# A change to a kernel

A Trainium2 kernel in raw Bass. Each change is traced through the code before it is run; then its result is given, and at the end why.

## The inputs

From the reference program:

~~~python
D_MODEL = 1024
BATCH = 1
SEQ = 512
DEPTH = 1
CHUNK = 64
HEAD_DIM = 64
N_HEADS_FOX = 8
N_HEADS_CHUNK = 8
WIDTH_FOX = N_HEADS_FOX * HEAD_DIM
WIDTH_CHUNK = N_HEADS_CHUNK * HEAD_DIM
LEFT_CHUNKS = 8
BAND_CHUNKS = LEFT_CHUNKS + 1
REL_CLIP = 128
Q_BLOCK = 128
D_FF = 2816
CONV_WIDTH = 3
LN_EPS = 1e-5
N_MOD = 6
PROJ_SIZES = (WIDTH_FOX, WIDTH_FOX, WIDTH_FOX, N_HEADS_FOX,
              WIDTH_CHUNK, WIDTH_CHUNK, WIDTH_CHUNK, D_MODEL, D_MODEL)
PROJ_COLS = sum(PROJ_SIZES)
DEPTH_2 = 2
N_MIXERS = 2
N_META = 16
N_HEADS = 16
QK_NOPE_DIM = 64
QK_ROPE_DIM = 32
QK_HEAD_DIM = QK_NOPE_DIM + QK_ROPE_DIM
V_HEAD_DIM = 64
Q_LORA_RANK = 384
KV_LORA_RANK = 256
ROPE_THETA = 10000.0
POOL_WINDOWS = (2, 4, 8, 16)
N_POOL_GROUPS = len(POOL_WINDOWS)
POOL_GROUP_DIM = D_MODEL // N_POOL_GROUPS
NORM_EPS = 1e-6
N_MLA_LAYERS = len(range(0, DEPTH_2, N_MIXERS))
N_POOL_LAYERS = DEPTH_2 - N_MLA_LAYERS
_drawn_inputs = setup_inputs
def setup_inputs(seed=0):
    out = dict(first_inputs(seed))
    for name, value in second_inputs(seed + 1).items():
        if name != "x":
            out[name + "_2"] = value
    return out
def setup_inputs(seed=0):
    import zlib
    import numpy as np
    out = dict(_drawn_inputs(seed))
    spreads = {}
    factors = {'rel_bias': 2.98, 'conv_b': 5.038, 'b_ada': 2.886, 'ffn_conv_b_2': 5.217}
    for name, (base, spread) in spreads.items():
        noise = np.random.default_rng([zlib.crc32(name.encode()), seed]).standard_normal(out[name].shape)
        drawn = base * np.exp(spread * noise) if base else spread * noise
        out[name] = __import__('jax').numpy.asarray(drawn.astype(out[name].dtype))
    for name, factor in factors.items():
        out[name] = (out[name] * factor).astype(out[name].dtype)
    return out
~~~

## The kernel

This version passes the check below. Parts that the changes do not touch are left out, as marked.

~~~python
from contextlib import ExitStack
import concourse.bass as bass
from concourse import mybir
P = 128
D = 1024
KD = D // P
S1 = 512
META = 16
S2 = S1 + META
H1 = 8
H2 = 16
FF = 2816
# ... lines 13 to 19 left out
BLK = 1024
C_PAD = P - META
SHIFT = 16
RING = 4
# ... lines 24 to 29 left out
ds = bass.ds
# ... lines 31 to 36 left out
DOWN_ROWS = (1,) * (24 - KF) + (2,) * (KF - 12)
BLK0, _n = {}, 0
for _name, _b, _t in STAGES:
    BLK0[_name] = _n
    _n += _b * _t
# ... lines 42 to 48 stand in the diff
    "uv": [(5, 0, 0), (5, 1, 0)], "wo": [(4, 3, 0)],
    "up_b": [(4, 3, 0)], "down_b": [(4, 11, 0)], "pool": [(4, 0, 0), (4, 1, 0)], "up_c": [(4, 3, 0)],
    "down_c": [(4, 11, 0)],
}
NB = {name: b for name, b, _ in STAGES}
FULL0, FREE0, _f, _u = {}, {}, 0, [0, 0, 0, 0]
TAILS = {"wo": (1, 4), "down_b": (1, 4), "pool": (0, 8), "down_c": (1, 4)}
TAIL_N = {name: j for j, name in enumerate(TAILS)}
TAIL0 = {name: sum(n for _, n in list(TAILS.values())[:j]) for name, j in TAIL_N.items()}
def tiles_in(name, k, before=None):
# ... lines 59 to 87 left out
VEC, _v = {}, 0
for _name, _w in [("c", 8), ("b_ada", 48), ("ln1_g", 8), ("ln1_b", 8), ("ln2_g", 8), ("ln2_b", 8),
                  ("b_f", 1), ("qk_scale", 4), ("rel_far", 8), ("sel", 8),
                  ("mix_pre", 16), ("mix_post", 16), ("ffn_pre", 16), ("ffn_post", 16),
                  ("q_norm", 3), ("kv_norm", 2), ("pool_scale", 8), ("eps", 2),
                  ("cnt", 64), ("conv", 3 * 4 * 2 * KF)]:
    VEC[_name] = _v
    _v += _w
# ... lines 96 to 101 stand in the diff
            return ctx.enter_context(nc.sbuf_tensor(name, [P, cols], dt))
        def region(*tensors):
            with ExitStack() as over:
                return [over.enter_context(nc.sbuf_tensor(n, [P, c], dt)) for n, c, dt in tensors]
        def sem(name):
            return ctx.enter_context(nc.semaphore(name))
        X = sb("X", KD * S2)
        (PT_hi, PT_lo) = region(("PT_hi", 2 * 4 * 256, F32R), ("PT_lo", 2 * 4 * 256, F32R))
        w_raw = sb("w_raw", RING * BLK)
        w_hi = sb("w_hi", RING * BLK, F32R)
        w_lo = sb("w_lo", RING * BLK, F32R)
        (work_r,) = region(("work_r", 4 * S2, F32R))
        work = sb("work", 4 * S2)
        RS = sb("RS", S2)
        vec = sb("vec", NVEC)
        mod = sb("mod", 48)
        modp = sb("modp", 48)
        ident = sb("ident", P)
        ones = sb("ones", P)
# ... lines 121 to 124 left out
        cond = sb("cond", 8)
        small = sb("small", 12)
        (m_out,) = region(("m_out", KD * S2, F32))
        v_raw2, kr = region(("v_raw2", 5 * D, F32), ("kr", S2, F32))
        (_, sqx) = region(("over_H_hi", KD * S2, F32), ("sqx", KD * S2, F32))
# ... lines 130 to 136 stand in the diff
            ("rel_raw", 2 * 256, F32), ("rel_hi", 2 * 2 * 256, F32R), ("rel_lo", 2 * 2 * 256, F32R),
            ("q_hi", S1, F32R), ("q_lo", S1, F32R), ("k_hi", 2 * S1, F32R), ("k_lo", 2 * S1, F32R),
            ("sel_bf", 8 * P, BF16), ("F_bf", S1, BF16), ("F_tmp", S1, BF16))
        (O_split, mg_hi, mg_lo, gate, acc) = region(
            ("O_split", SHIFT + 16 * S1, F32R), ("mg_hi", KD * S1, F32R), ("mg_lo", KD * S1, F32R),
# ... lines 142 to 150 left out
        (OQ_lo, OK_hi) = region(("OQ_lo", H2 * S2 - SHIFT, F32R), ("OK_hi", SHIFT + KD * S2, F32R))
        (pool_s, pool_o, pool_c) = region(
            ("pool_s", (KD + 20) * PADDED, F32), ("pool_o", KD * S2, F32), ("pool_c", KD * 16, F32))
        PS = ctx.enter_context(nc.psum_tensor("PS", [P, 4, 2 * 512], F32))
        w_in = [sem(f"w_in{i}") for i in range(RING)]
        w_hi_ok, w_lo_ok = sem("w_hi_ok"), sem("w_lo_ok")
# ... lines 157 to 166 stand in the diff
        x4_ok = sem("x4_ok")
        xr_ok = sem("xr_ok")
        x_ok = sem("x_ok")
        t_ok, t_hi, h_ok = sem("t_ok"), sem("t_hi"), sem("h_ok")
        f_z, f_ln, f_ok = sem("f_z"), sem("f_ln"), sem("f_ok")
        zero_ok = sem("zero_ok")
        q_ok = sem("q_ok")
        rw_ok, rq_ok = sem("rw_ok"), sem("rq_ok")
        kr_ok, rope_hi, rope_lo = sem("kr_ok"), sem("rope_hi"), sem("rope_lo")
        vh_ok = sem("vh_ok")
        kh_ok, kl_ok, qh_ok, ql_ok = sem("kh_ok"), sem("kl_ok"), sem("qh_ok"), sem("ql_ok")
        rel_in, rel_ok, rh_ok, rl_ok = sem("rel_in"), sem("rel_ok"), sem("rh_ok"), sem("rl_ok")
        s1_full, nmax1_ok, p1_ok, pn1_ok = sem("s1_full"), sem("nmax1_ok"), sem("p1_ok"), sem("pn1_ok")
        pt1_full, pt1_hi, pt1_lo, pv1_done = sem("pt1_full"), sem("pt1_hi"), sem("pt1_lo"), sem("pv1_done")
        o1_hi, o1_lo = sem("o1_hi"), sem("o1_lo")
        stg_hi, stg_lo = sem("stg_hi"), sem("stg_lo")
        s_full, nmax_ok = sem("s_full"), sem("nmax_ok")
        p_ok, pn_ok = sem("p_ok"), sem("pn_ok")
        pt_full, pt_hi, pt_lo = sem("pt_full"), sem("pt_hi"), sem("pt_lo")
        pv_done = sem("pv_done")
        o_hi, o_lo = sem("o_hi"), sem("o_lo")
        a_ok, mh_ok, ml_ok = sem("a_ok"), sem("mh_ok"), sem("ml_ok")
        y_ok, s_ok, mid_ok, midh_ok, midl_ok = (sem(s) for s in ("y_ok", "s_ok", "mid_ok", "midh_ok", "midl_ok"))
        out_done = sem("out_done")
        def halves(name):
            return sem(name + "_a"), sem(name + "_b")
        tail_ok, sqm_ok, sum_ok = halves("tail_ok"), halves("sqm_ok"), halves("sum_ok")
        mo_a = sem("mo_a")
# ... lines 195 to 198 left out
        pad_ok, gp_step = sem("pad_ok"), sem("gp_step")
        def x1(k):
            return X[:, k * S2 + META:(k + 1) * S2]
        def ht(t, k, n=S1):
            return t[:, k * S2:k * S2 + n]
# ... lines 204 to 209 left out
        def pooled(e, chain, ks, s, t_ok):
# ... lines 211 to 218 left out
            while step < w:
                for k in ks:
                    n = KD + POOL_SUM0[k] + i
                    chain.wait(back)
# ... lines 223 to 226 left out
            for k in ks:
                o, c = pool_o[:, k * S2:(k + 1) * S2], pool_c[:, k * 16:k * 16 + 16]
                chain.wait(back)
                if s:
                    e.scalar_tensor_tensor(o[:, a:b], padded(at[k], a, b), 1.0 / w, padded(k, a, b), ALU.mult,
                                           ALU.subtract).then_inc(t_ok, 1)
# ... lines 233 to 243 left out
        def v1(name, i):
            c = VEC[name]
            if isinstance(i, int):
                return vec[:, c + i:c + i + 1]
            return vec[:, ds(i + c, 1)]
        def wtile(t, slot, kk, m, cols=4):
            o = slot * BLK + (kk * cols + m) * P
            return t[:, o:o + P]
        def psum1(k):
            return PS[:, k, 0:S1]
# ... lines 254 to 257 left out
        def wait_tile(eng, name, bi, i, g=0):
            n, end, _ = BATCH[name][bi]
            if i == n - 1:
                eng.wait_ge(w_used, g * NB[name] + (BLK0[name] + end + 1 + RING))
            else:
                per = sum(x[0] - 1 for x in BATCH[name])
                own = sum(x[0] - 1 for x in BATCH[name][:bi])
                eng.wait_ge(full, g * per + (FULL0[name] + own + i + 1))
        def wait_out(eng, name, bi, i, g=0):
# ... lines 267 to 285 left out
        class Chain:
            def __init__(self, eng, s):
                self.eng, self.s, self.base, self.k, self.g, self.per = eng, s, 0, 0, None, 0
            def done(self, ins):
                ins.then_inc(self.s, 1)
                self.k += 1
            def wait(self, back=0):
                n = self.base + self.k - back
                self.eng.wait_ge(self.s, n if self.g is None else self.g * self.per + n)
# ... lines 295 to 299 left out
        def over_pairs(eng, pairs, U, step, chain=None, per=0):
# ... lines 301 to 350 left out
        def o_psum1(par):
            return PS[64 * par:64 * par + 64, 3, par * S1:par * S1 + S1]
        def o_part1(p, par, lo):
            o = SHIFT + ((p // FOX1) * 8 + 4 * lo + p % FOX1) * S1
            return O_split[64 * par:64 * par + 64, o:o + S1]
# ... lines 356 to 394 stand in the diff
            sp.wait_ge(pv1_done, 4 * PAIRS1)
            n1 = n0 + -n0 % 4
            for n in range(n0, n1):
                load_w(n, n % 4)
            with sp.Fori(0, (NSTREAM - n1) // 4) as g:
                for j in range(4):
                    load_w(g * 4 + (n1 + j), j)
            for n in range(NSTREAM - NSTREAM % 4, NSTREAM):
                load_w(n, n % 4)
            for s in range(2):
                a, b = max(META, HALVES[s][0]), HALVES[s][1]
                for k in range(KD):
                    sp.wait_ge(xh_ok[s], TAIL_N["down_c"] * KD + k + 1)
                    sp.dma_start(yT[k][:, a - META:b - META], X[:, k * S2 + a:k * S2 + b]).then_inc(out_done, 16)
            sp.wait_ge(out_done, 2 * 16 * KD)
        @block.tensor
        def _(pe):
            cnt_ = {"sq": 0, "norm": 0}
            pe.sem_inc(w_used, RING)
            pe.sem_inc(pt_full, 2)
            pe.sem_inc(pv_done, 2)
            def spans(T):
                return [(0, S1, 0)] if T == S1 else [(0, HALF2, COL2), (HALF2, S2, COL2)]
            def mm3(out, w_h, w_l, x_h, x_l, cuts, start, stop):
                last = None
                for i, (w, x) in enumerate(((w_l, x_h), (w_h, x_l), (w_h, x_h))):
                    for a, b, c0 in cuts:
                        last = pe.matmul(out[:, c0 + a:c0 + b], w, x[:, a:b], start=start and i == 0,
                                         stop=stop and i == 2)
                return last
            def begin(name, batch, i, g):
                pe.wait_ge(free[(BATCH[name][batch][2] + i) % 4], free_before(name, batch, i, g) + 1)
            def batch(name, bi, g, n, blocks, tiles, kks, cols, x, T, h_ready=None):
                done = 0
                for bi_, b in enumerate(blocks):
                    slot = (BLK0[name] + b) % RING
                    kk = kks[bi_] if isinstance(kks, tuple) else kks
                    pe.wait_ge(w_lo_ok, n + (b + 1 + RING))
                    for m in range(tiles):
                        if bi_ == 0:
                            begin(name, bi, m, g)
                        for k in range(kk):
                            kt = done + k
# ... lines 438 to 445 stand in the diff
                    last.then_inc(w_used, 1)
                    done += kk
            def norm(n, T, ready, mean, src, four=0):
# ... lines 449 to 456 stand in the diff
                        for a, b, c0 in spans(T):
                            last = pe.matmul(PS[:, 1, c0 + a:c0 + b], ones[:, :], x[:, a:b],
                                             start=k == first, stop=k == n - 1)
                    last.then_inc(n_mean, 1)
                if cnt_["norm"]:
                    pe.wait_ge(n_rs, cnt_["norm"])
                cnt_["norm"] += 1
                for k in range(n):
                    cnt_["sq"] += 1
                    pe.wait_ge(n_sq, cnt_["sq"])
                    for a, b, c0 in spans(T):
                        square = ht(work, k % (4 if mean else 2), T)
                        last = pe.matmul(PS[:, 0, c0 + a:c0 + b], ones[:, :], square[:, a:b],
                                         start=k == 0, stop=k == n - 1)
                    last.then_inc(n_sq_used, 1)
            def hx(T):
                return lambda k: (ht(H_hi, k, T), ht(H_lo, k, T))
            def attention1():
                def scores(n):
# ... lines 476 to 485 left out
                    for j, (l, r) in enumerate(((q_lo, kh), (q_hi, kl), (q_hi, kh))):
                        for par in range(2):
                            rows = slice(64 * par, 64 * par + 64)
                            pe.matmul(scores1(n, par)[:, 0:w], l[rows, qs], r[rows, 0:w], start=j == 0, stop=False,
                                      skip_group_check=True)
                    for par in range(2):
                        out = scores1(n, par)
                        if p < FOX1:
                            o = (2 * p + par) * P
                            pe.matmul(out[:, 0:w], sel_bf[:, o:o + P], F_bf[:, 0:w], start=False, stop=False,
                                      skip_group_check=True)
                        else:
                            lo = 0 if i else P
                            for t in (rel_lo, rel_hi):
                                pe.matmul(out[:, (i - 1) * QB + lo:(i + 1) * QB], ident_r[:, :],
                                          rel_part1(t, p, par)[:, lo:256], start=False, stop=False,
                                          skip_group_check=True)
                    mask = causal_bf if p < FOX1 else chunk_bf
                    for par in range(2):
                        last = pe.matmul(scores1(n, par)[:, qs], ident_bf[:, :], mask[:, :], start=False, stop=True,
                                         skip_group_check=True)
# ... lines 507 to 550 left out
            def attention2():
# ... lines 552 to 555 left out
                def scores(p, t):
# ... lines 557 to 568 left out
                    pe.matmul(out[0:qn, c0 + q0:c0 + ke], ident_bf[:, 0:qn], causal_bf[:, 0:ke - q0],
                              start=False, stop=True, skip_group_check=True).then_inc(s_full, 1)
                def turn_over(p, w):
# ... lines 572 to 576 left out
                    for j in range(i + 1):
                        k0, kn = keys[j]
# ... lines 579 to 603 left out
                def step(p, t, first, last):
# ... lines 605 to 610 left out
                    if t == nq + 1:
                        outputs(p, 0, True)
                    elif t == 1 and not first:
                        outputs(p - 1, 1, True)
                    turn_over(p, t)
# ... lines 616 to 630 stand in the diff
            with pe.Fori(0, 4) as g:
                batch("qk", 0, g, g * 4 + BLK0["qk"], range(4), 4, 2, 4, hx(S1), S1, (h_ok, 0))
                ada_turn(g + 2)
            with pe.Fori(0, 2) as g:
                for b in range(4):
                    slot = (BLK0["v"] + b) % RING
                    pe.wait_ge(w_lo_ok, g * 4 + (BLK0["v"] + b + 1 + RING))
                    for t in range(4):
                        if b == 0:
                            begin("v", 0, t, g)
                        for k in range(2):
                            kt = b * 2 + k
                            wr = slice(slot * BLK + k * 512, slot * BLK + k * 512 + 512)
                            hs = slice(kt * S2 + t * P, kt * S2 + t * P + P)
                            for j, (l, r) in enumerate(((H_lo, w_hi), (H_hi, w_lo), (H_hi, w_hi))):
                                last = pe.matmul(PS[:, t, 0:512], l[:, hs], r[:, wr],
                                                 start=kt == 0 and j == 0, stop=kt == 7 and j == 2)
                        if b == 3 and t < 3:
# ... lines 649 to 654 stand in the diff
            def ox(kind):
                o = SHIFT + (0 if kind == "fox" else 8) * S1
                return lambda k: (O_split[:, o + k * S1:o + (k + 1) * S1],
                                  O_split[:, o + (4 + k) * S1:o + (5 + k) * S1])
# ... lines 659 to 678 left out
            def half_block(n, s, rows, k0, x, start, stop, begin_tile=None, told=0, teller=None, h_wait=None):
                slot = n % RING
                w_ready(n)
                for m in range(4):
                    if begin_tile is not None:
                        begin_tile(m)
                    for k in range(rows):
                        if m == 0 and h_wait is not None:
                            h_wait(k0 + k)
                        xh, xl = x(k0 + k)
# ... lines 689 to 693 left out
            def bank_free(name, slot, s):
                wait_half_out(pe, name, s, TAILS[name][1] - 4 + slot)
# ... lines 696 to 712 left out
            def tail(name, x, rows):
# ... lines 714 to 716 left out
                if nb > 4:
                    done = 0
                    for b in range(nb - 4):
                        slot = (n0 + b) % RING
                        w_ready(n0 + b)
                        for m in range(4):
                            if b == 0:
                                begin(name, 0, m, 1)
                            for k in range(rows[b]):
                                xh, xl = x(done + k)
# ... lines 727 to 730 left out
                for s in range(2):
                    done = r0
                    for b in range(nb - 4, nb):
                        first, final = b == 0, b == nb - 1
                        last = half_block(n0 + b, s, rows[b], done, x, first, final,
                                          begin_tile=(lambda m: begin(name, 0, m, 1)) if first else None,
                                          told=(4 - s) * final, teller=tail_ok[s])
# ... lines 738 to 758 left out
            def pool_half(s):
                for b in range(2):
                    n = BLK0["pool"] + b
                    slot = n % RING
                    w_ready(n)
                    for m in range(4):
# ... lines 765 to 774 left out
                        for k in range(2):
# ... lines 776 to 780 left out
                            xh, xl = hx(S2)(kt)
# ... lines 782 to 803 left out
            with pe.Fori(0, 2) as g:
                for b in range(4):
                    slot = (BLK0["uq"] + b) % RING
                    pe.wait_ge(w_lo_ok, g * 4 + (BLK0["uq"] + b + 1 + RING))
                    for j in range(2):
                        m = (2 * b + j) % 4
                        begin("uq", b, j, g)
                        for k in range(3):
                            pe.wait_ge(h_ok, 24 + k + 1)
                            xh, xl = cx(0)(k)
# ... lines 814 to 817 left out
            for b in range(2):
                slot = (BLK0["uk"] + b) % RING
                pe.wait_ge(w_lo_ok, BLK0["uk"] + b + 1 + RING)
                for m in range(4):
                    begin("uk", b, m, 0)
                    for k in range(2):
                        xh, xl = cx(3)(k)
# ... lines 825 to 829 left out
            for b in range(2):
                slot = (BLK0["uv"] + b) % RING
# ... lines 832 to 875 left out
        def _(gp):
# ... lines 877 to 960 left out
            def pooled_gp(s):
# ... lines 962 to 975 left out
                two, four = KD + POOL_SUM0[2], KD + POOL_SUM0[2] + 1
# ... lines 977 to 1019 left out
        def _(act_):
            cnt_ = {"sq": 0, "xc": 0, "ln": 0, "t": 0, "four": 0}
# ... lines 1022 to 1027 left out
            def upper(name, b, g=0):
                n = BLK0[name] + b
                slot = n % RING
                per = NB[name]
                act_.wait_ge(w_in[slot], g * (16 * per // RING) + 16 * (n // RING + 1))
                act_.wait_ge(w_used, g * per + (n + 1))
                o = slice(slot * BLK, (slot + 1) * BLK)
                copy(w_hi[:, o], w_raw[:, o]).then_inc(w_hi_ok, 1)
# ... lines 1036 to 1046 left out
            def loop(name, turns, take=None, per=0):
                with act_.Fori(0, turns) as g:
                    chain.turn(g, per)
                    stage(name, g, None if take is None else lambda bi: take(g, bi))
                chain.end(turns)
            def norm(n, T, eps, src, ready, mean=False):
                if cnt_["t"]:
                    act_.wait_ge(h_ok, cnt_["t"])
                bufs = 4 if mean else 2
                for k in range(n):
                    if mean:
                        cnt_["xc"] += 1
                        act_.wait_ge(n_xc, cnt_["xc"])
                    else:
                        ready(k)
                    if k >= bufs:
                        act_.wait_ge(n_sq_used, cnt_["sq"] + 1 - bufs)
                    act_.activation(ht(work, k % bufs, T), src(k), ACT.Square).then_inc(n_sq, 1)
                    cnt_["sq"] += 1
                deviation(n, T, eps)
# ... lines 1067 to 1094 left out
            def take_half(name, s, tiles=range(4), scale=None):
                four = TAILS[name][1] == 4
# ... lines 1097 to 1127 left out
            def split(n, T, hi, scale=None, shift=None):
                for k in range(n):
                    cnt_["t"] += 1
                    act_.wait_ge(t_ok, cnt_["t"])
                    if scale is not None:
                        w = ht(work, k % 2, T)
                        chain.done(act_.activation(w, w, ACT.Identity, bias=mod[:, shift * 8 + k:shift * 8 + k + 1],
                                                   scale=modp[:, scale * 8 + k:scale * 8 + k + 1]))
                        chain.wait()
                    copy(hi(k), ht(work, k % 2, T)).then_inc(t_hi, 1)
# ... lines 1138 to 1156 left out
            def attention1():
                def exps(n, par):
# ... lines 1159 to 1162 left out
                    act_.activation(p_buf1(n, par), scores1(n, par)[:, 0:keys_to1(n)], ACT.Exp,
                                    bias=small[:, c:c + 1], accum_out=small[:, 4 + c:5 + c]).then_inc(p1_ok, 1)
# ... lines 1165 to 1200 left out
            def attention2():
# ... lines 1202 to 1217 left out
                def weights(p, w):
# ... lines 1219 to 1227 left out
                    copy(PT2_hi[:, :].rearrange("p (j t) -> p j t", t=T)[:, 0:nj, q0:q0 + qn],
                         PS[:, 2, po:po + nj * qn].rearrange("p (j t) -> p j t", t=qn)).then_inc(pt_hi, 1)
                def take_out(p):
                    act_.wait_ge(pv_done, p * 4 + 6)
                    copy(OK_hi[:, ds(p * S2 + SHIFT, S2)], PS[:, 3, 256:256 + S2]).then_inc(o_hi, 1)
# ... lines 1233 to 1252 left out
            def ffn(up, down, T, layer, mid0):
                def take(g, _):
                    act_.wait_ge(midl_ok, g * 2 + (mid0 + 1))
                    for m in range(4):
                        wait_tile(act_, up, 0, m, g)
                        c = layer * 8 * KF + 4 * m
                        act_.activation(ht(work, m, T), psumT(m, T), ACT.Identity,
                                        bias=v1("conv", g * 16 + (c + 3)), scale=v1("conv", g * 16 + (c + 2)))\
# ... lines 1261 to 1264 left out
                    for j in range(2):
                        act_.wait_ge(mid_ok, g * 2 + (mid0 + j + 1))
                        copy(mid_hi[:, ds((g * 2 + j) * S2, T)], ht(work, 2 * j + 1, T)).then_inc(midh_ok, 1)
                loop(up, 11, take)
                log_and_exp()
                if T == S1:
                    loop(down, 2)
# ... lines 1272 to 1284 stand in the diff
                                           ACT.Exp, scale=-1.0))
                chain.wait()
                act_.activation(work[0:8, 3 * S2:3 * S2 + S1], work[0:8, 3 * S2:3 * S2 + S1],
                                ACT.Ln, bias=1.0).then_inc(f_ln, 1)
# ... lines 1289 to 1294 stand in the diff
            def take_v(g, _):
                for m in range(4):
                    wait_tile(act_, "v", 0, m, g)
                    copy(V_hi[:, ds(g * 512 + m * D, 512)], psum1(m)).then_inc(vh_ok, 1)
            loop("v", 2, take_v)
            attention1()
            def take_merge(g, bi):
                for m in range(4):
# ... lines 1303 to 1310 left out
                    if bi == 3:
                        act_.wait_ge(a_ok, g * 4 + (4 + m + 1))
                        copy(mg_hi[:, ds((g * 4 + m) * S1, S1)], acc[:, m * S1:(m + 1) * S1]).then_inc(mh_ok, 1)
            loop("merge", 2, take_merge)
            log_and_exp()
            loop("out", 2)
            norm(KD, S1, 0, x1, None, True)
            affine("ln1_g", "ln1_b", 0)
            norm(KD, S1, 0, lambda k: ht(XC, k), None, True)
            split(KD, S1, lambda k: ht(H_hi, k), 4, 3)
            ffn("up_a", "down_a", S1, 0, 0)
            norm(KD, S1, 0, x1, None, True)
            affine("ln2_g", "ln2_b", KD)
# ... lines 1324 to 1330 stand in the diff
            split(KD, S2, lambda k: ht(H_hi, k, S2))
            stage("dqkv")
            norm(3, S2, 1, lambda k: ht(Q2, k, S2), lambda k: wait_out(act_, "dqkv", 0, k))
            split(3, S2, lambda k: ht(c_hi, k, S2))
            norm(2, S2, 1, lambda k: ht(Q2, 3 + k, S2),
                 lambda k: wait_out(act_, "dqkv", k, 3 if k == 0 else 0))
            split(2, S2, lambda k: ht(c_hi, 3 + k, S2))
# ... lines 1338 to 1350 left out
            for k in range(4):
                act_.wait_ge(free[k], FREE0["wo"][k] + 1)
# ... lines 1353 to 1413 left out
            root(1, 7)
        @block.vector
        def _(v):
            cnt_ = {"r0": 0, "mean": 0, "hi": 0}
# ... lines 1418 to 1424 stand in the diff
            v.sem_inc(a_ok, 4)
            v.sem_inc(ml_ok, 4)
            def loop(turns, per, body):
                with v.Fori(0, turns) as g:
                    chain.turn(g, per)
                    body(g)
                chain.end(turns)
            def less_mean(n, T, src, xc):
                cnt_["mean"] += 1
                v.wait_ge(n_mean, cnt_["mean"])
# ... lines 1435 to 1437 left out
            def norm(n, T, eps, src=None, xc=None):
                if xc is not None:
                    less_mean(n, T, src, xc)
                cnt_["r0"] += 1
                a, b, r0 = ht(work, 0, T), ht(work, 1, T), ht(work, 3, T)
                rs = RS[:, 0:T]
                v.wait_ge(n_ln, cnt_["r0"])
                chain.done(v.tensor_scalar(b, psumT(0, T), 1.0 / (n * P), eps, ALU.mult, ALU.add))
                v.wait_ge(n_r0, cnt_["r0"])
                chain.done(v.scalar_tensor_tensor(a, r0, -0.5, r0, ALU.mult, ALU.mult))
                chain.wait()
                chain.done(v.tensor_tensor(a, a, b, ALU.mult))
                chain.wait()
                v.scalar_tensor_tensor(rs, a, 1.5, r0, ALU.add, ALU.mult).then_inc(n_rs, 1)
                v.wait_ge(n_rs, cnt_["r0"])
            def split(n, T, make, hi, lo):
                for k in range(n + 1):
                    if k < n:
                        if k >= 2:
                            v.wait_ge(h_ok, cnt_["hi"])
                        make(k, ht(work, k % 2, T)).then_inc(t_ok, 1)
                    if k:
                        cnt_["hi"] += 1
                        v.wait_ge(t_hi, cnt_["hi"])
                        v.tensor_tensor(lo(k - 1), ht(work, (k - 1) % 2, T), hi(k - 1).bitcast(F32), ALU.subtract)\
# ... lines 1463 to 1490 stand in the diff
                    b = vec[:, VEC["b_ada"] + part * 8:VEC["b_ada"] + part * 8 + 8]
# ... lines 1492 to 1520 stand in the diff
            while step < S1:
                chain.wait()
                chain.done(v.tensor_copy(fb[:, 0:step], fa[:, 0:step]))
                chain.done(v.tensor_tensor(fb[:, step:], fa[:, step:], fa[:, :S1 - step], ALU.add))
                fa, fb = fb, fa
                step *= 2
            chain.wait()
            chain.done(v.tensor_scalar(fb, fa, -1.0, None, ALU.mult))
            chain.wait()
            chain.done(v.tensor_copy(F_bf[0:8, :], fb))
            chain.wait()
            chain.done(v.tensor_tensor(fa, fb, F_bf[0:8, :], ALU.subtract))
            chain.wait()
            chain.done(v.tensor_copy(F_tmp[0:8, :], fa))
            chain.wait()
            chain.done(v.tensor_copy(F_bf[32:40, :], F_tmp[0:8, :]))
# ... lines 1537 to 1550 stand in the diff
                    o = ds(g * 512 + m * D, 512)
                    v.tensor_tensor(V_lo[:, o], psum1(m), V_hi[:, o].bitcast(F32), ALU.subtract).then_inc(free[m], 1)
            loop(2, 0, take_v)
            def attention1():
                def far(p):
# ... lines 1556 to 1560 left out
                def maximum(n):
# ... lines 1562 to 1566 left out
                    v.tensor_reduce(small[:, c:c + 2], both, AX.X, ALU.max, negate=True).then_inc(nmax1_ok, 1)
                def normalize(n, par):
# ... lines 1569 to 1572 left out
                    chain.wait()
                    pb = p_buf1(n, par)
                    v.tensor_scalar(pb, pb, r, None, ALU.mult).then_inc(pn1_ok, 1)
                def weights(n, par):
                    v.wait_ge(pt1_hi, 2 * n + par + 1)
                    v.tensor_tensor(pt_part1(PT_lo, n, par), pt_psum1(n, par),
                                    pt_part1(PT_hi, n, par).bitcast(F32), ALU.subtract).then_inc(pt1_lo, 1)
                def take_out(p):
                    for par in range(2):
                        v.wait_ge(o1_hi, 2 * p + par + 1)
                        v.tensor_tensor(o_part1(p, par, 1), o_psum1(par), o_part1(p, par, 0).bitcast(F32),
                                        ALU.subtract).then_inc(o1_lo, 1)
# ... lines 1585 to 1600 left out
            def attention2():
# ... lines 1602 to 1610 left out
                def normalize(p, w):
# ... lines 1612 to 1615 left out
                    chain.wait()
# ... lines 1617 to 1693 left out
            def ffn(up, T, layer, y0, mid0):
                def body(g):
                    for j in range(2):
                        for tap in range(2):
                            for m in (2 * j, 2 * j + 1):
# ... lines 1699 to 1705 left out
                                ins = v.scalar_tensor_tensor(y[:, s:], u[:, :T - s], w, y[:, s:], ALU.mult, ALU.add)
# ... lines 1707 to 1927 left out
    for part in range(2):
# ... lines 1929 to 1961 left out
    for taps, bias in layers:
# ... lines 1963 to 1966 left out
def kernel(**inputs):
# ... lines 1968 to 1973 left out
    consts = np.concatenate([np.eye(P), np.where(s <= q, 0, neg), np.where((q < 64) & (s >= 64), neg, 0)], 1)
# ... lines 1975 to 1998 left out
~~~

## The check

Each version is built for the chip and then run in the instruction-level simulator with its race detector on. The run must end, and the outputs must be finite and agree with the reference within bounds. A version can fail by a data race, a semaphore race, a deadlock, NaN or inf, wrong values, a read of memory that it has not written, or a refusal by the build. The simulator fills memory that was never written with NaN and refuses most reads of bytes that still belong to an earlier tile. The race detector takes semaphore waits and drains, with what follows from them, as order. Queue order serves between TensorE's matmuls and transposes, except in the row-tile case below; on another engine it does not order a compute instruction's write after an earlier compute instruction's read, whatever the distance. It also counts as data races, when nothing orders them, two engines on one PSUM bank and 32-partition quadrant, reads included; two matmuls from different row tiles of one tiling mode into one bank and quadrant; and two Pool instructions in which different Q7 cores both read or both write the same 16 partitions, the cores being counted from each operand's start partition. A wait on an engine's compute instruction covers its earlier compute instructions. Most reads of SBUF or PSUM bytes last written under another tensor's name are refused, padding included.

## Change 1, to the kernel above

~~~diff
--- before.py
+++ after.py
@@ -42,7 +42,7 @@
 NBLK = _n
 NSTREAM = NBLK + RING
 BATCH = {
-    "forget": [(1, 0, 0)], "qk": [(4, 3, 0)], "v": [(4, 3, 0)],
+    "forget": [(1, 0, 3)], "qk": [(4, 3, 0)], "v": [(4, 3, 0)],
     "merge": [(4, 3, 0), (4, 5, 0), (4, 9, 0), (4, 11, 0)],
     "out": [(4, 3, 0)], "up_a": [(4, 3, 0)], "down_a": [(4, 11, 0)], "dqkv": [(4, 3, 0), (2, 5, 0)],
     "uq": [(2, 0, 0), (2, 1, 2), (2, 2, 0), (2, 3, 2)], "uk": [(4, 0, 0), (4, 1, 0)],
@@ -96,6 +96,8 @@
 NVEC = _v
 SET_UP = 14
 ADA_ORDER = (1, 0, 2, 3, 4, 5)
+ADA_PE = (5, 6, 7)
+ADA_DVE = KD - len(ADA_PE)
 def program(nc, xT, meta, stream, ada, vecs, consts, rel, rope, yT):
     with ExitStack() as ctx:
         def sb(name, cols, dt=F32):
@@ -130,7 +132,7 @@
         H_hi = sb("H_hi", KD * S2, F32R)
         H_lo = sb("H_lo", KD * S2, F32R)
         (_, QK, XC, ada_w, ada_acc) = region(
-            ("shift", SHIFT, F32), ("QK", 16 * S1, F32), ("XC", KD * S2, F32), ("ada_w", 4 * D, F32),
+            ("shift", SHIFT, F32), ("QK", 16 * S1, F32), ("XC", KD * S2, F32), ("ada_w", KD * D, F32),
             ("ada_acc", D, F32))
         (_, _, V_hi, V_lo, rel_raw, rel_hi, rel_lo, q_hi, q_lo, k_hi, k_lo, sel_bf, F_bf, F_tmp) = region(
             ("shift_", SHIFT, F32), ("over_QK", 16 * S1, F32), ("V_hi", 4 * D, F32R), ("V_lo", 4 * D, F32R),
@@ -157,10 +159,13 @@
         w_used = sem("w_used")
         full = sem("full")
         free = [sem(f"free{i}") for i in range(4)]
-        x_in, cst_in, set_up, tab_in = sem("x_in"), sem("cst_in"), sem("set_up"), sem("tab_in")
+        x_in = [sem(f"x_in{k}") for k in range(KD)]
+        meta_in, vec_in = sem("meta_in"), sem("vec_in")
+        cst_in, set_up, tab_in = sem("cst_in"), sem("set_up"), sem("tab_in")
         dve, act = sem("dve_step"), sem("act_step")
-        ada_in = [sem(f"ada_in{i}") for i in range(4)]
-        ada_used, ada_mm, cond_ok = sem("ada_used"), sem("ada_mm"), sem("cond_ok")
+        ada_in = [sem(f"ada_in{i}") for i in range(KD)]
+        ada_used, ada_pe, ada_mm, cond_ok = sem("ada_used"), sem("ada_pe"), sem("ada_mm"), sem("cond_ok")
+        shift_ok = sem("shift_ok")
         n_mean, n_xc, n_sq, n_sq_used, n_ln, n_r0, n_rs = (
             sem(s) for s in ("n_mean", "n_xc", "n_sq", "n_sq_used", "n_ln", "n_r0", "n_rs"))
         sq4_ok, sum4_ok = sem("sq4_ok"), sem("sum4_ok")
@@ -356,39 +361,48 @@
         block = ctx.enter_context(nc.Block())
         @block.sync
         def _(sp):
-            sp.dma_start(vec[:, :], vecs).then_inc(cst_in, 16)
-            sp.dma_start(ident[:, :], consts[:, 0:P]).then_inc(cst_in, 16)
-            sp.dma_start(work[:, 0:2 * P], consts[:, P:]).then_inc(cst_in, 16)
-            sp.dma_start(X[:, :].rearrange("p (k t) -> p k t", k=KD)[:, :, META:S2],
-                         xT.rearrange("k p t -> p k t")).then_inc(x_in, 16)
-            sp.dma_start(X[:, :].rearrange("p (k t) -> p k t", k=KD)[:, :, 0:META],
-                         meta.rearrange("k p t -> p k t")).then_inc(x_in, 16)
+            for k in range(KD):
+                sp.dma_start(X[:, k * S2 + META:(k + 1) * S2], xT[k]).then_inc(x_in[k], 16)
             def load_w(n, slot):
                 sp.wait_ge(w_lo_ok, n + 1)
                 sp.dma_start(w_raw[:, slot * BLK:(slot + 1) * BLK],
                              stream[ds(n, 1)].rearrange("a p c -> p (a c)")).then_inc(w_in[slot], 16)
             def load_ada(n, slot):
-                sp.wait_ge(ada_used, n + 1)
+                if isinstance(n, int) and n < KD:
+                    pass
+                elif isinstance(n, int) and n < 3 * KD:
+                    c, k = divmod(n - KD, KD)
+                    if k in ADA_PE:
+                        sp.wait_ge(ada_pe, c * len(ADA_PE) + ADA_PE.index(k) + 1)
+                    else:
+                        sp.wait_ge(ada_used, c * ADA_DVE + k + 1)
+                else:
+                    sp.wait_ge(ada_used, n + (2 * ADA_DVE - 3 * KD + 1))
                 sp.dma_start(ada_w[:, slot * D:(slot + 1) * D],
                              ada[ds(n, 1)].rearrange("a p c -> p (a c)")).then_inc(ada_in[slot], 16)
-            for n in range(4):
+            for n in range(0, 8):
                 load_ada(n, n)
-            for n in range(4):
-                load_w(n, n)
-            for n in range(4, 12):
-                load_ada(n, n % 4)
-            for n in range(4, 8):
+            load_w(0, 0)
+            for n in range(8, 12):
+                load_ada(n, n % KD)
+            load_w(1, 1)
+            for n in range(12, 16):
+                load_ada(n, n % KD)
+            for n in range(2, 6):
                 load_w(n, n % 4)
-            for n in range(12, 20):
-                load_ada(n, n % 4)
+            sp.dma_start(X[:, :].rearrange("p (k t) -> p k t", k=KD)[:, :, 0:META],
+                         meta.rearrange("k p t -> p k t")).then_inc(meta_in, 16)
+            for n in range(16, 24):
+                load_ada(n, n % KD)
+                if n % 4 == 3:
+                    load_w(6 + n // 20, (6 + n // 20) % 4)
             with sp.Fori(0, 3) as g:
                 for j in range(4):
                     for i in (2 * j, 2 * j + 1):
-                        load_ada(g * 8 + (20 + i), i % 4)
+                        load_ada(g * 8 + (24 + i), i)
                     load_w(g * 4 + (8 + j), j)
-            for j in range(4):
-                load_ada(44 + j, j)
-                load_w(20 + j, j)
+            for n in range(20, 24):
+                load_w(n, n % 4)
             n0 = BLK0["merge"] + RING
             for n in range(24, n0):
                 load_w(n, n % 4)
@@ -438,8 +452,8 @@
                             if m == 0 and h_ready is not None:
                                 pe.wait_ge(h_ready[0], h_ready[1] + kt + 1)
                             xh, xl = x(kt)
-                            last = mm3(PS[:, m, :], wtile(w_hi, slot, k, m, cols), wtile(w_lo, slot, k, m, cols),
-                                       xh, xl, spans(T), bi_ == 0 and k == 0,
+                            last = mm3(PS[:, (BATCH[name][bi][2] + m) % 4, :], wtile(w_hi, slot, k, m, cols),
+                                       wtile(w_lo, slot, k, m, cols), xh, xl, spans(T), bi_ == 0 and k == 0,
                                        bi_ == len(blocks) - 1 and k == kk - 1)
                         if bi_ == len(blocks) - 1 and m < tiles - 1:
                             last.then_inc(full, 1)
@@ -449,8 +463,10 @@
                 if mean:
                     first = 3 if four else 0
                     for k in range(first, n):
-                        if four and k == first:
+                        if k == first and four:
                             pe.wait_ge(x4_ok, four)
+                        elif isinstance(ready, list):
+                            pe.wait_ge(ready[k], 16)
                         elif ready is not None:
                             pe.wait_ge(ready[0], ready[1] + k + 1)
                         x = ht(m_out, 0) if four and k == first else src(k)
@@ -616,15 +632,27 @@
                 scores(0, 0)
                 over_pairs(pe, pairs, U, step)
                 outputs(pairs - 1, 1, True)
-            pe.wait_ge(set_up, SET_UP)
-            pe.wait_ge(x_in, 32)
-            norm(KD, S1, None, True, x1)
+            pe.wait_ge(set_up, 1)
+            norm(KD, S1, x_in, True, x1)
+            def ada_rows(w, col, start, stop):
+                for m in range(KD):
+                    last = pe.matmul(PS[:, 3, 512 + m:513 + m], w[:, m * P:(m + 1) * P], col, start=start and m == 0,
+                                     stop=stop, skip_group_check=True)
+                return last
             def ada_turn(c):
-                pe.wait_ge(ada_used, c * KD + (KD + 4))
-                for m in range(KD):
-                    last = pe.matmul(PS[:, 3, 512 + m:513 + m], ada_acc[:, m * P:(m + 1) * P], ones[:, 0:1],
-                                     start=True, stop=True, skip_group_check=True)
-                last.then_inc(ada_mm, 1)
+                first = isinstance(c, int)
+                if first:
+                    if c:
+                        pe.wait_ge(shift_ok, c)
+                    else:
+                        pe.wait_ge(cond_ok, 1)
+                    for i, k in enumerate(ADA_PE):
+                        pe.wait_ge(ada_in[k], 16 * (c + 1))
+                        ada_rows(ada_w[:, k * D:(k + 1) * D], cond[:, k:k + 1], i == 0, False).then_inc(ada_pe, 1)
+                    pe.wait_ge(ada_used, (c + 1) * ADA_DVE)
+                else:
+                    pe.wait_ge(ada_used, c * KD + (2 * ADA_DVE - KD))
+                ada_rows(ada_acc, ones[:, 0:1], not first, True).then_inc(ada_mm, 1)
             ada_turn(0)
             ada_turn(1)
             batch("forget", 0, 0, BLK0["forget"], [0], 1, 8, 1, hx(S1), S1, (h_ok, 0))
@@ -649,6 +677,7 @@
                             last.then_inc(full, 1)
                     last.then_inc(w_used, 1)
             pe.wait_ge(free[0], FREE0["merge"][0] + 1)
+            pe.wait_ge(set_up, SET_UP)
             pe.wait_ge(f_ok, 1)
             attention1()
             pe.wait_ge(o1_lo, 2 * PAIRS1)
@@ -1272,13 +1301,21 @@
                 else:
                     take_first(down)
                     last_uppers(down)
-            act_.wait_ge(cst_in, 48)
+            act_.dma_start(vec[:, :], vecs).then_inc(vec_in, 16)
+            act_.dma_start(ident[:, :], consts[:, 0:P]).then_inc(cst_in, 16)
+            act_.dma_start(work[:, 0:2 * P], consts[:, P:]).then_inc(cst_in, 16)
+            act_.wait_ge(vec_in, 16)
             act_.activation(cond[:, :], vec[:, VEC["c"]:VEC["c"] + KD], ACT.Silu).then_inc(cond_ok, 1)
             log_and_exp()
-            for b in range(RING):
+            norm(KD, S1, 0, lambda k: ht(XC, k), None, True)
+            for b in range(RING - 1):
                 upper("forget", b)
-            norm(KD, S1, 0, lambda k: ht(XC, k), None, True)
-            split(KD, S1, lambda k: ht(H_hi, k), 1, 0)
+            cnt_["t"] += KD
+            act_.wait_ge(shift_ok, 2)
+            for k in range(KD):
+                act_.wait_ge(t_ok, k + 1)
+                act_.activation(ht(H_hi, k), ht(XC, k), ACT.Identity, bias=mod[:, k:k + 1]).then_inc(t_hi, 1)
+            upper("forget", RING - 1)
             def take_forget(_):
                 act_.wait_ge(f_z, 1)
                 chain.done(act_.activation(work[0:8, 3 * S2:3 * S2 + S1], work[0:8, 3 * S2:3 * S2 + S1],
@@ -1289,6 +1326,7 @@
             stage("forget", 0, take_forget)
             loop("qk", 4)
             wait_out(act_, "qk", 0, 0, 1)
+            act_.wait_ge(ada_used, 2 * ADA_DVE + 4 * KD)
             round_k1(0)
             for i in range(NQ1):
                 round_q1(0, i)
@@ -1324,7 +1362,7 @@
             act_.wait_ge(w_used, BLK0["dqkv"] + RING)
             act_.dma_start(cos_t[:, :], rope[0]).then_inc(tab_in, 16)
             act_.dma_start(sin_t[:, :], rope[1]).then_inc(tab_in, 16)
-            act_.wait_ge(x_in, 32)
+            act_.wait_ge(meta_in, 16)
             x2 = lambda k: ht(X, k, S2)
             x_new = lambda base: (lambda k: act_.wait_ge(x_ok, base + k + 1))
             norm(KD, S2, 1, x2, x_new(24))
@@ -1418,7 +1456,6 @@
             chain = Chain(v, dve)
             for k in range(4):
                 v.sem_inc(free[k], 1)
-            v.sem_inc(ada_used, 4)
             v.sem_inc(pt_lo, 2)
             v.sem_inc(o_lo, 1)
             v.sem_inc(midl_ok, 1)
@@ -1463,28 +1500,30 @@
                             .then_inc(h_ok, 1)
             v.memset(ones[:, :], 1.0).then_inc(set_up, 1)
             v.memset(F_bf[:, :], 0.0).then_inc(set_up, 1)
-            v.wait_ge(cst_in, 48)
+            v.wait_ge(cst_in, 32)
             for t, src in ((ident_bf, ident[:, :]), (causal_bf, work[:, 0:P]), (chunk_bf, work[:, P:2 * P]),
                            (ident_r, ident[:, :])):
                 v.tensor_copy(t[:, :], src).then_inc(set_up, 1)
-            v.wait_ge(set_up, 1)
-            for h in range(8):
-                v.tensor_scalar(sel_bf[:, h * P:(h + 1) * P], ones[:, :], v1("sel", h), None, ALU.mult)\
-                    .then_inc(set_up, 1)
-            def ada_part(c, g=None, k0=0, k1=KD):
-                for k in range(k0, k1):
-                    n = c * KD + k
-                    off = (lambda x, per: x) if g is None else (lambda x, per: g * per + x)
-                    v.wait_ge(ada_in[k % 4], off(16 * (n // 4 + 1), 32))
-                    w = ada_w[:, (k % 4) * D:(k % 4 + 1) * D]
+            def ada_part(c, g=None):
+                for k in range(ADA_DVE if g is None else KD):
+                    if g is None:
+                        v.wait_ge(ada_in[k], 16 * (c + 1))
+                    else:
+                        v.wait_ge(ada_in[k], g * 16 + 16 * (c + 1))
+                    w = ada_w[:, k * D:(k + 1) * D]
                     if k == 0:
+                        if g is None and c:
+                            v.wait_ge(ada_mm, c)
                         ins = v.tensor_scalar(ada_acc[:, :], w, cond[:, 0:1], None, ALU.mult)
                     else:
-                        v.wait_ge(ada_used, off(n + 4, 8))
+                        if g is None:
+                            v.wait_ge(ada_used, c * ADA_DVE + k)
+                        else:
+                            v.wait_ge(ada_used, g * KD + (2 * ADA_DVE + k))
                         ins = v.scalar_tensor_tensor(ada_acc[:, :], w, cond[:, k:k + 1], ada_acc[:, :],
                                                      ALU.mult, ALU.add)
                     ins.then_inc(ada_used, 1)
-            def ada_out(c, part):
+            def ada_out(c, part, told=None):
                 v.wait_ge(ada_mm, c + 1)
                 if isinstance(part, int):
                     m, mp = (t[:, part * 8:part * 8 + 8] for t in (mod, modp))
@@ -1492,29 +1531,56 @@
                 else:
                     m, mp = (t[:, ds(part * 8, 8)] for t in (mod, modp))
                     b = vec[:, ds(part * 8 + VEC["b_ada"], 8)]
-                chain.done(v.tensor_tensor(m, PS[:, 3, 512:520], b, ALU.add))
-                chain.wait()
+                ins = v.tensor_tensor(m, PS[:, 3, 512:520], b, ALU.add)
+                if told is not None:
+                    ins.then_inc(told, 1)
+                    v.wait_ge(told, c + 1)
+                else:
+                    chain.done(ins)
+                    chain.wait()
                 chain.done(v.tensor_scalar(mp, m, 1.0, None, ALU.add))
             v.wait_ge(cond_ok, 1)
-            ada_part(0, None, 0, 4)
-            v.wait_ge(x_in, 32)
+            for k in range(KD):
+                v.wait_ge(x_in[k], 16)
             less_mean(KD, S1, x1, lambda k: ht(XC, k))
-            ada_part(0, None, 4, 8)
+            ada_part(0)
             norm(KD, S1, LN_EPS)
-            ada_out(0, ADA_ORDER[0])
+            ada_out(0, ADA_ORDER[0], shift_ok)
             ada_part(1)
-            ada_out(1, ADA_ORDER[1])
+            chain.wait()
             def over_deviation(src):
                 return lambda k, out: v.tensor_tensor(out, src(k), RS[:, 0:S1], ALU.mult)
-            chain.wait()
             hh, hl = (lambda k: ht(H_hi, k)), (lambda k: ht(H_lo, k))
-            split(KD, S1, over_deviation(lambda k: ht(XC, k)), hh, hl)
+            def weigh_xc(k):
+                x = ht(XC, k)
+                v.scalar_tensor_tensor(x, x, modp[:, 8 + k:9 + k], RS[:, 0:S1], ALU.mult, ALU.mult).then_inc(t_ok, 1)
+            for k in range(KD // 2):
+                weigh_xc(k)
+            ada_out(1, ADA_ORDER[1], shift_ok)
+            for k in range(KD):
+                if k < KD // 2:
+                    weigh_xc(KD // 2 + k)
+                cnt_["hi"] += 1
+                v.wait_ge(t_hi, cnt_["hi"])
+                v.scalar_tensor_tensor(hl(k), ht(XC, k), mod[:, k:k + 1], hh(k).bitcast(F32), ALU.add, ALU.subtract)\
+                    .then_inc(h_ok, 1)
             wait_tile(v, "forget", 0, 0)
             fa, fb = work[0:8, 2 * S2:2 * S2 + S1], work[0:8, 3 * S2:3 * S2 + S1]
-            v.tensor_scalar(fa, PS[0:8, 0, 0:S1], vec[0:8, VEC["b_f"]:VEC["b_f"] + 1], None, ALU.add)\
-                .then_inc(free[0], 1)
+            v.tensor_scalar(fa, PS[0:8, 3, 0:S1], vec[0:8, VEC["b_f"]:VEC["b_f"] + 1], None, ALU.add)\
+                .then_inc(free[3], 1)
             wait_out(v, "forget", 0, 0)
             v.scalar_tensor_tensor(fb, fa, -1.0, fa, ALU.mult, ALU.max).then_inc(f_z, 1)
+            for h in range(8):
+                v.tensor_scalar(sel_bf[:, h * P:(h + 1) * P], ones[:, :], v1("sel", h), None, ALU.mult)\
+                    .then_inc(set_up, 1)
+            def take_qk(g):
+                ada_part(2, g)
+                for m in range(4):
+                    wait_tile(v, "qk", 0, m, g)
+                    v.tensor_scalar(QK[:, ds((g * 4 + m) * S1, S1)], psum1(m), v1("qk_scale", g), None, ALU.mult)\
+                        .then_inc(free[m], 1)
+                ada_out(g + 2, g + 2)
+            loop(4, 2, take_qk)
             v.wait_ge(f_ln, 1)
             chain.done(v.scalar_tensor_tensor(fa, fa, 0.0, fb, ALU.min, ALU.subtract))
             step = 1
@@ -1537,14 +1603,6 @@
             chain.done(v.tensor_tensor(fb, fa, F_tmp[0:8, :], ALU.subtract))
             chain.wait()
             v.tensor_copy(F_bf[64:72, :], fb).then_inc(f_ok, 1)
-            def take_qk(g):
-                ada_part(2, g)
-                for m in range(4):
-                    wait_tile(v, "qk", 0, m, g)
-                    v.tensor_scalar(QK[:, ds((g * 4 + m) * S1, S1)], psum1(m), v1("qk_scale", g), None, ALU.mult)\
-                        .then_inc(free[m], 1)
-                ada_out(g + 2, g + 2)
-            loop(4, 2, take_qk)
             def take_v(g):
                 for m in range(4):
                     v.wait_ge(vh_ok, g * 4 + (m + 1))
~~~

### Trace

1. The diff in its order.
   - BATCH moves forget to bank index 3.
   - ADA_PE and ADA_DVE are added.
   - ada_w grows from 4 to 8 slots.
   - x_in becomes eight semaphores, and meta_in, vec_in, ada_pe and shift_ok are new.
   - SP reorders its loads and gets new waits for ada.
   - PE `batch` takes its bank from BATCH, and `norm` accepts a list.
   - `ada_turn` gains PE products for k=5..7 and new start flags.
   - The wait for SET_UP moves to just before attention1.
   - ACT issues the constant DMAs, runs the norm before the weight uppers, writes H_hi straight from XC, and waits on ada_used before `round_k1(0)`.
   - DVE loses its ada_used seed, gets new ada counts, uses `weigh_xc` in place of `split`, moves the sel_bf writes later, and moves take_qk before the F scan.

2. Space and overlay, in fp32 words from the region's start. QK is 16..8208, XC ..12432, ada_w ..20624 and ada_acc ..21648. The other view has V_hi 8208..12304, V_lo ..16400, rel_raw ..16912, rel_hi ..17936, rel_lo ..18960, q_hi ..19472, q_lo ..19984, k_hi ..21008, k_lo ..22032, sel_bf ..22544, F_bf ..22800 and F_tmp ..23056. The longer view is unchanged, so the region does not grow. F_bf and sel_bf, written early, lie past ada_acc.

3. Ada counts. DVE increments ada_used 5 times for c=0, 5 for c=1, then 8 per turn: 5, 10, 18, 26, 34, 42.
   - SP n=8 waits for 1 and n=12 for 5. n=13..15 wait ada_pe 1..3. n=16 waits for 6 and n=21 for ada_pe 4. n=24 waits for n-13=11, which is chunk 16's use. n=47 waits for 34, which is chunk 39's use.
   - Each reload follows the last reader of its slot. DVE waits ada_in[k] at 16(c+1), or 48+16g in the loop, which matches one DMA per slot and turn.
   - PE in the loop waits c*8+2: 18 at c=2 and 42 at c=5. The removed seed of 4 appears in no printed wait.

4. Do the new start flags lose a sum? `start=start and m==0`: at i=0, m=0 clears bank 7's bits over all four quadrants, and m=1..7 find clear bits and overwrite. i=1, i=2 and the ada_acc rows accumulate. In the loop `not first` is True, so m=0 clears again. The Trainium skill's PSUM page says a matmul without first_mm overwrites where the bit is clear and adds where it is set, so all eight columns come out right.
   - PE writes turn 1 after `pe.wait_ge(shift_ok, c)`, and shift_ok is raised by the DVE instruction that reads the bank.
   - Turn 2 waits for ada_used 18, after ada_out(1). ada_acc is rewritten only after ada_mm.

5. Is forget's bank consistent? PE writes PS[:, 3], bank 6, after free[3]'s seed. DVE reads PS[0:8, 3, 0:S1] and increments free[3]. The ada result is in bank 7. qk tile 0 reuses index 0 after h_ok, hence after the norm's reads. The FREE0 arithmetic is left out, but uq already uses offset 2 in the same field.

6. Constants. ACT waits vec_in before cond. DVE waits cst_in 32 for two DMAs, and reads vec only after cond_ok. ACT's first Square into work waits n_xc, after DVE's mask copies. `log_and_exp` runs earlier than the mask DMA's completion, and its body is left out. The sel_bf writes read ones: DVE has waited n_mean, which follows PE's wait on set_up 1. SET_UP = 1+1+4+8 = 14, and PE waits for it before attention1.

7. H split. weigh_xc reads modp 8..15 (c=0, part 1) after `chain.wait()`, and RS after n_rs. ACT reads mod 0..7 after shift_ok 2 and XC after t_ok k+1. DVE forms H_lo after t_hi k+1. That is XC·(1+scale)·RS + shift less its rounded part, as before. The totals of t_ok, t_hi and h_ok are 8 each, and `cnt_["t"] += KD` keeps later waits aligned. ada_out with `told` makes one chain step. In the loop it makes two, matching per=2.

8. Can SP's order close a cycle? load_w(4) needs block 0's low part, whose upper follows ACT's norm. The norm needs x_in and DVE, neither behind load_w. PE turn 1 needs chunks 13..15, queued before load_w(2). load_w(7) needs upper 3, after H_hi, which needs shift_ok 2 and chunks up to 15. In Fori trip 0, chunk 24 waits for take_qk(0)'s first use, whose chunks 16..23 are queued. Trip 1's chunk 32 needs ada_used 19, after qk g=0 on blocks 1..4. Trip 2's chunk 40 needs qk g=1 on blocks 5..8, queued by trip 0. load_w(18) needs block 10 used, in qk g=2, which needs DVE's take_qk(1) only. No cycle.

9. Meta columns: PE and DVE no longer wait for them. ACT waits meta_in 16 before the second layer's norm, and DVE's use of x2 follows n_ln from ACT. X's first-layer accesses start at META. Closed.

10. Overlaid writers that now fall on the wider ada_w. `act_.wait_ge(ada_used, 2 * ADA_DVE + 4 * KD)` is 42, so q_hi and k_hi are written after the last DVE read of every slot. The first half of k_hi ends at 20496, before ada_acc at 20624. V_hi follows the same wait, and V_lo on DVE follows ada_mm 6.

11. k_lo starts at 21008, inside ada_acc (20624..21648), where it was not before. Is its first write ordered after PE's read in ada_turn(5)? ACT's wait of 42 covers the DVE writes, not that PE read. If DVE writes k_lo, ada_out's wait on ada_mm 6 orders it. If Pool writes it after kh_ok, it needs a further wait. The writer and the rel_raw loader are in lines left out. rel_raw and rel_hi already overlapped the old ada_acc (16528..17552), so some ordering after ada_mm had to exist there. Nothing printed decides it.

12. F scan after qk: fa and fb sit in work slots 2 and 3, read after f_ln. PE waits f_ok before attention1. DVE has no wait on ACT's V work between them, so the move does not block.

13. Weighing. Every printed count, bank and order closes. The riskiest new access is the rounding area over the enlarged ada_w, closed on ACT by the wait for ada_used 42. What remains open is a possible race of k_lo's first write with PE's last ada_acc read, depending on left-out lines. The forecast is a pass, with a data race the likeliest failure.

Verdict before the run: it passes the check (chance of passing: 64 in 100).

### Result

The version passed the check. It also gave the right result on a Trainium2 chip.

## Why change 1 passed

A near version failed with a data race:

~~~text
RaceCondition: Single-core race (core 0)
WRITE(k_hi) without proper synchronization with prior op READ(ada_w) which is DVE instruction #108, but this WRITE is only synchronized with DVE instructions through #98.
[cut]
~~~

From that version to this one:

~~~diff
--- before.py
+++ after.py
@@ -1327,4 +1327,5 @@
             loop("qk", 4)
             wait_out(act_, "qk", 0, 0, 1)
+            act_.wait_ge(ada_used, 2 * ADA_DVE + 4 * KD)
             round_k1(0)
             for i in range(NQ1):
~~~

Widening `ada_w` to eight slots is the riskiest edit. In words from the region's start, slot 7 now spans 19600 to 20624 and `k_hi` spans 19984 to 21008; with four slots, `ada_w` ended at 16528 and did not reach `k_hi`. Before `round_k1(0)`, ACT otherwise has `wait_out(act_, "qk", 0, 0, 1)`, which concerns turn 1 of `take_qk`, and whatever follows from the waits on `w_used` inside `loop("qk", 4)`. Those waits follow PE's work, and PE's blocks of turn 3 wait only for DVE's work up to turn 2, while DVE reads slot 7 again in `ada_part` of turn 3.

`act_.wait_ge(ada_used, 2 * ADA_DVE + 4 * KD)` closes this. DVE increments 5 + 5 times, then 8 in each of four turns, so 42 is the last read. It cannot block: ACT has already finished `loop("qk", 4)`, and DVE reaches 42 before turn 3's tile waits.

The near version differs only by lacking that line. Its message says `WRITE(k_hi)` is ordered only through DVE #98 while `READ(ada_w)` is DVE #108. The write is likely in `round_k1(0)`, whose body is left out. The read is likely turn 3's slot 7: if #98 is the last tile of turn 2, two instructions of `ada_out` and the eight of `ada_part` end at #108. The deciding rule comes from the check and the message: a write to aliased bytes needs a semaphore wait or a drain, with what follows from them, that covers the last reader on another engine.

The trace in hindsight. The forecast was right. Step 10 decided it: it ties `q_hi` and `k_hi` to the wait of 42, and step 3 derives that count; the near version's message confirms the hazard. Step 11 left open whether `k_lo`'s first write follows PE's last read of `ada_acc`, because the writer is in lines left out; the pass shows no race there in the simulator. Steps 5 and 6 also rested partly on left-out lines, the `FREE0` arithmetic and `log_and_exp`, and the pass settles both for this check.

To carry over. When a buffer in an overlaid region grows, recompute which tensors of the other view it now covers, and check that each one's first writer waits for the final count of the grown buffer's readers, rather than for an earlier loop turn.
